# A change to a kernel

A Trainium2 kernel in Tile for eight cores. Each change is traced through the code before it is run; then its result is given, and at the end why.

## The inputs

From the reference program:

~~~python
D_MODEL = 1024
BATCH = 1
SEQ = 1024
DEPTH = 2
N_MIXERS = 2
N_LRU_LAYERS = (DEPTH + 1) // 2
N_SB_LAYERS = DEPTH // 2
LRU_HEADS = max(4, D_MODEL // 64)
LRU_BLOCK = max(16, (((4 * D_MODEL) // 3) // LRU_HEADS) // 16 * 16)
LRU_WIDTH = LRU_HEADS * LRU_BLOCK
LRU_C = 8.0
CONV_WIDTH = 4
SB_HEAD_DIM = 64
SB_HEADS = max(4, D_MODEL // SB_HEAD_DIM)
SB_WIDTH = SB_HEADS * SB_HEAD_DIM
Q_BLOCK = 128
RMS_EPS = 1e-6
kernel_name = "hybrid_rglru_stickbreaking_trunk"
_drawn_inputs = setup_float32
def setup_float32(seed: int = 0) -> dict:
    key = jax.random.key(0)
    ks = jax.random.split(key, 12)
    f32 = jnp.float32
    x = jax.random.normal(ks[0], (BATCH, SEQ, D_MODEL), f32)
    norm_g = 1.0 + 0.02 * jax.random.normal(ks[1], (DEPTH, D_MODEL), f32)
    final_norm_g = 1.0 + 0.02 * jax.random.normal(ks[2], (D_MODEL,), f32)
    lru_w_in = jax.random.normal(ks[3], (N_LRU_LAYERS, D_MODEL, 2 * LRU_WIDTH), f32) * D_MODEL ** -0.5
    lru_conv_w = jax.random.normal(ks[4], (N_LRU_LAYERS, CONV_WIDTH, LRU_WIDTH), f32) * CONV_WIDTH ** -0.5
    lru_conv_b = 0.01 * jax.random.normal(ks[5], (N_LRU_LAYERS, LRU_WIDTH), f32)
    lru_w_gates = jax.random.normal(ks[6], (N_LRU_LAYERS, LRU_HEADS, LRU_BLOCK, 2 * LRU_BLOCK), f32) * LRU_BLOCK ** -0.5
    lru_b_gates = 0.01 * jax.random.normal(ks[7], (N_LRU_LAYERS, LRU_HEADS, 2 * LRU_BLOCK), f32)
    u = jax.random.uniform(ks[8], (N_LRU_LAYERS, LRU_WIDTH), f32, minval=0.9, maxval=0.999)
    a0 = u ** (1.0 / LRU_C)
    lru_lambda = jnp.log(a0) - jnp.log1p(-a0)
    lru_w_out = jax.random.normal(ks[9], (N_LRU_LAYERS, LRU_WIDTH, D_MODEL), f32) * LRU_WIDTH ** -0.5
    sb_w_in = jax.random.normal(ks[10], (N_SB_LAYERS, D_MODEL, 4 * SB_WIDTH), f32) * D_MODEL ** -0.5
    sb_w_out = jax.random.normal(ks[11], (N_SB_LAYERS, SB_WIDTH, D_MODEL), f32) * SB_WIDTH ** -0.5
    return {"x": x, "norm_g": norm_g, "final_norm_g": final_norm_g,
            "lru_w_in": lru_w_in, "lru_conv_w": lru_conv_w, "lru_conv_b": lru_conv_b,
            "lru_w_gates": lru_w_gates, "lru_b_gates": lru_b_gates, "lru_lambda": lru_lambda,
            "lru_w_out": lru_w_out, "sb_w_in": sb_w_in, "sb_w_out": sb_w_out}
def setup_float32(seed=0):
    import zlib
    import numpy as np
    out = dict(_drawn_inputs(seed))
    spreads = {}
    factors = {'norm_g': 3.594, 'final_norm_g': 2.784, 'lru_b_gates': 8.0}
    for name, (base, spread) in spreads.items():
        noise = np.random.default_rng([zlib.crc32(name.encode()), seed]).standard_normal(out[name].shape)
        drawn = base * np.exp(spread * noise) if base else spread * noise
        out[name] = __import__('jax').numpy.asarray(drawn.astype(out[name].dtype))
    for name, factor in factors.items():
        out[name] = (out[name] * factor).astype(out[name].dtype)
    return out
def setup_inputs():
    return {k: jnp.asarray(v).astype(jnp.bfloat16) for k, v in setup_float32(0).items()}
~~~

## The kernel

This version passes the check below.

~~~python
from concourse import mybir
import concourse.bass as bass
BF = mybir.dt.bfloat16
F32 = mybir.dt.float32
AF = mybir.ActivationFunctionType
OP = mybir.AluOpType
GROUPS = [list(range(8))]
ALL = ("core_a", "core_b", "hbm")
EPS = 1e-6
BIG = 30000.0
def input_shard_spec():
    return {
        "lru_conv_w": (None, None, ALL),
        "lru_conv_b": (None, ALL),
        "lru_w_gates": (None, ALL, None, None),
        "lru_b_gates": (None, ALL, None),
        "lru_lambda": (None, ALL),
    }
def kernel(tc, ins, outs):
    nc = tc.nc
    V, S, G, T, SY = nc.vector, nc.scalar, nc.gpsimd, nc.tensor, nc.sync
    out = outs[0][0]
    x = ins["x"][0]
    from contextlib import ExitStack
    es = ExitStack()
    with es:
        wp = es.enter_context(tc.sbuf_pool(name="wp", bufs=1))
        wo1 = wp.tile([128, 10, 1024], BF, name="wo1")
        wo2 = wp.tile([128, 8, 1024], BF, name="wo2")
        sbw = wp.tile([128, 8, 512], BF, name="sbw")
        sbr = sbw
        h2T = [wp.tile([128, 8, 4, 128], BF, name=f"h2T{i}") for i in range(2)]
        rB = wp.tile([128, 8, 129], F32, name="rB")
        rbo = wp.tile([128, 129], F32, name="rbo")
        x2b = [wp.tile([128, 512], BF, name=f"x2b{i}") for i in range(2)]
        h2o = [wp.tile([128, 4, 128], BF, name=f"h2o{i}") for i in range(2)]
        xown = wp.tile([128, 1024], BF, name="xown")
        x2 = wp.tile([128, 1024], F32, name="x2")
        fg = wp.tile([128, 1024], BF, name="fg")
        ident = wp.tile([128, 128], BF, name="ident")
        identf = wp.tile([128, 128], F32, name="identf")
        negtri = wp.tile([128, 128], BF, name="negtri")
        selw = wp.tile([128, 255], BF, name="selw")
        ygr = wp.tile([128, 2, 5, 128], BF, name="ygr")
        ogr = wp.tile([128, 8, 128], BF, name="ogr")
        kA = wp.tile([128, 2, 1024], BF, name="kA")
        qA = wp.tile([128, 2, 1024], BF, name="qA")
        mhalf = wp.tile([128, 8], F32, name="mhalf")
        stat2 = wp.tile([128, 8], F32, name="stat2")
        prm = wp.tile([128, 28], F32, name="prm")
        prmb = wp.tile([128, 28], BF, name="prmb")
        lru = ExitStack()
        lp = lru.enter_context(tc.sbuf_pool(name="lp", bufs=1))
        pst = lru.enter_context(tc.psum_pool(name="pst", bufs=3))
        psm = lru.enter_context(tc.psum_pool(name="psm", bufs=5))
        xs = [lp.tile([128, 1024], BF, name=f"x{i}") for i in range(8)]
        xT = [lp.tile([128, 8, 512], BF, name=f"xT{i}") for i in range(2)]
        wir = [lp.tile([128, 8, 160], BF, name=f"wir{i}") for i in range(2)]
        rstdB = [lp.tile([128, 512], F32, name=f"rstdB{i}") for i in range(2)]
        xbs = [lp.tile([80, 1040], BF, name=f"xbs{i}") for i in range(2)]
        xc = [lp.tile([96, 1024], BF, name=f"xc{i}") for i in range(2)]
        wg = lp.tile([96, 2, 160], BF, name="wg")
        praw = [lp.tile([n, 128], BF, name=f"praw{i}") for i, n in enumerate((8, 2, 10, 8))]
        L = lp.tile([80, 2], F32, name="L")
        m4L = lp.tile([80, 2], F32, name="m4L")
        p2L = lp.tile([80, 2], F32, name="p2L")
        diag = lp.tile([80, 8, 80], BF, name="diag")
        ssq = [lp.tile([128, 4], F32, name=f"ssq{i}") for i in range(2)]
        rs = [lp.tile([128, 4], F32, name=f"rs{i}") for i in range(2)]
        yg = [lp.tile([80, 8, 128], BF, name=f"yg{i}") for i in range(2)]
        junk = lp.tile([128, 512], BF, name="junk")
        sqj = lp.tile([128, 1024], BF, name="sqj")
        def quad(name, dt):
            return [[lp.tile([80, 512], dt, name=f"{name}{h}{f}") for f in range(2)] for h in range(2)]
        thr, thi, av = quad("thr", F32), quad("thi", BF), quad("av", F32)
        Wv = thr
        gs, thg, sg, p1, qq = quad("gs", BF), quad("thg", BF), quad("sg", BF), quad("p1", BF), quad("qq", BF)
        hh, sW = quad("hh", BF), quad("sW", BF)
        def warm(n):
            pw = psm.tile([128, 512], F32, name="pw", tag="m")
            for _ in range(n):
                T.matmul(pw[:], lhsT=junk[:, 0:128], rhs=junk[:], start=True, stop=True)
        ms = ExitStack()
        ms.enter_context(tc.manual_schedule())
        V.memset(ident[:], 1.0)
        V.memset(praw[1][:], 0.0)
        V.memset(praw[2][:], 0.0)
        V.memset(junk[:], 0.0)
        S.dma_start(out=praw[1][0:2, 0:80], in_=ins["lru_lambda"][0].rearrange("(h p) -> h p", p=80))
        S.activation(L[:], junk[0:80, 0:2], AF.Softplus)
        for i in range(8):
            SY.dma_start(out=xs[i][:], in_=x[128 * i:128 * i + 128, :])
            if i == 3:
                SY.dma_start(out=praw[0][:], in_=ins["norm_g"][0].rearrange("(k p) -> k p", p=128))
                SY.dma_start(out=praw[2][0:8, 0:80], in_=ins["lru_conv_w"][0].rearrange("k (h p) -> (k h) p", p=80))
                SY.dma_start(out=praw[2][8:10, 0:80], in_=ins["lru_conv_b"][0].rearrange("(h p) -> h p", p=80))
        pid = G.partition_id()
        G.affine_select(out=ident[:], in_=ident[:], pattern=[[1, 128]], base=0, channel_multiplier=-1,
                        compare_op=OP.is_equal, fill=0.0)
        def load_wi(p):
            G.dma_start(out=wir[p][:], in_=ins["lru_w_in"][0][:, bass.ds(pid * 160 + 1280 * p, 160)].rearrange("(k p) c -> p k c", p=128))
        load_wi(0)
        SY.dma_start(out=praw[3][:], in_=ins["norm_g"][1].rearrange("(k p) -> k p", p=128))
        SY.dma_start(out=wg[0:80], in_=ins["lru_w_gates"][0].rearrange("h i o -> i h o"))
        SY.dma_start(out=wg[80:81], in_=ins["lru_b_gates"][0].unsqueeze(0))
        for R in range(8):
            SY.dma_start(out=wo1[16 * R:16 * R + 16],
                         in_=ins["lru_w_out"][0][R * 160:R * 160 + 160].rearrange("(b a) d -> a b d", a=16))
        G.memset(mhalf[:], -0.5)
        G.memset(xc[0][64:96], 1.0)
        G.memset(xc[1][64:96], 1.0)
        load_wi(1)
        def load_sbw(w):
            G.dma_start(out=sbr[:, :, 128 * w:128 * w + 128],
                        in_=ins["sb_w_in"][0][:, bass.ds(pid * 128 + 1024 * w, 128)].rearrange("(k p) c -> p k c", p=128))
        SY.dma_start(out=wo2[:], in_=ins["sb_w_out"][0].rearrange("(k p) d -> p k d", p=128))
        SY.dma_start(out=fg[:], in_=ins["final_norm_g"][:].unsqueeze(0).to_broadcast([128, 1024]))
        V.tensor_copy(identf[:], ident[:])
        V.memset(xbs[0][:, 0:3], 0.0)
        V.memset(xbs[1][:, 0:3], 0.0)
        V.memset(qA[:], 0.0)
        V.memset(selw[:], 0.0)
        V.memset(selw[:, 127:128], 1.0)
        V.memset(negtri[:], -1.0)
        warm(5)
        def rsqrt(dst, src, n):
            V.tensor_scalar(out=src, in0=src, scalar1=1.0 / 1024.0, scalar2=EPS, op0=OP.mult, op1=OP.add)
            G.tensor_tensor(out=dst, in0=src, in1=mhalf[:, 0:n], op=OP.pow)
        def SQ(i):
            S.activation(sqj[:], xs[i][:], AF.Square, accum_out=ssq[i // 4][:, i % 4:i % 4 + 1])
        def TR(i):
            pt = pst.tile([128, 8, 128], BF, name="pt")
            for k in range(8):
                T.transpose(pt[:, k], xs[i][:, 128 * k:128 * k + 128], ident[:])
            V.tensor_copy(xT[i // 4][:, :, 128 * (i % 4):128 * (i % 4) + 128], pt[:])
        def BC(hf):
            pb = psm.tile([128, 512], F32, name="pb", tag="m")
            for i in range(4):
                T.matmul(pb[:, 128 * i:128 * i + 128], lhsT=rs[hf][:, i:i + 1].to_broadcast([128, 128]),
                         rhs=identf[:], start=True, stop=True)
            V.tensor_copy(rstdB[hf][:], pb[:])
        def inproj(p, h, hf, bc=None, ps=None, ks=range(8)):
            if ps is None:
                ps = psm.tile([80, 512], F32, name="ps", tag="m")
            for k in ks:
                T.matmul(ps[:], lhsT=wir[p][:, k, 80 * h:80 * h + 80], rhs=xT[hf][:, k], start=(k == 0), stop=(k == 7))
                if bc is not None and k == 5:
                    BC(bc)
            return ps
        def XBE(ps, h, f):
            V.tensor_tensor(out=xbs[h][:, 3 + 512 * f:3 + 512 * f + 512], in0=ps[:], in1=rstdB[f][0:80], op=OP.mult)
        def CONV(h, f):
            pc = psm.tile([80, 512], F32, name="pc", tag="m")
            for k in range(4):
                T.matmul(pc[:], lhsT=diag[:, 2 * k + h], rhs=xbs[h][:, 512 * f + k:512 * f + k + 512], start=(k == 0), stop=(k == 3))
            V.tensor_scalar(out=xc[h][0:80, 512 * f:512 * f + 512], in0=pc[:], scalar1=prm[0:80, 18 + h:19 + h], scalar2=None, op0=OP.add)
        def GATES(h, f):
            t = slice(512 * f, 512 * f + 512)
            pr = psm.tile([80, 512], F32, name="pr", tag="m")
            T.matmul(pr[:], lhsT=wg[0:81, h, 0:80], rhs=xc[h][0:81, t], start=True, stop=True)
            pi = psm.tile([80, 512], F32, name="pi", tag="m")
            T.matmul(pi[:], lhsT=wg[0:81, h, 80:160], rhs=xc[h][0:81, t], start=True, stop=True)
            S.activation(thr[h][f][:], pr[:], AF.Tanh, scale=0.5)
            S.activation(thi[h][f][:], pi[:], AF.Tanh, scale=0.5)
            S.activation(av[h][f][:], thr[h][f][:], AF.Exp, scale=m4L[:, h:h + 1], bias=m4L[:, h:h + 1])
            S.activation(Wv[h][f][:], thr[h][f][:], AF.Tanh, scale=p2L[:, h:h + 1], bias=p2L[:, h:h + 1])
            G.tensor_scalar(out=thi[h][f][:], in0=thi[h][f][:], scalar1=1.0, scalar2=1.0, op0=OP.mult, op1=OP.add)
            G.tensor_tensor(out=p1[h][f][:], in0=thi[h][f][:], in1=xc[h][0:80, t], op=OP.mult)
        def SQRT(h, f):
            S.activation(sW[h][f][:], Wv[h][f][:], AF.Sqrt, scale=1.0 / 16.0)
        def QQ(h, f):
            V.scalar_tensor_tensor(out=qq[h][f][:], in0=av[h][f][:], scalar=1.0, in1=p1[h][f][:], op0=OP.add, op1=OP.mult)
        def SCAN(h, f):
            V.tensor_tensor(out=qq[h][f][:], in0=sW[h][f][:], in1=qq[h][f][:], op=OP.mult)
            V.tensor_tensor_scan(out=hh[h][f][:], data0=av[h][f][:], data1=qq[h][f][:],
                                 initial=(0.0 if f == 0 else hh[h][0][:, 511:512]), op0=OP.mult, op1=OP.add)
        def GE(pg, h, f):
            V.tensor_tensor(out=gs[h][f][:], in0=pg[:], in1=rstdB[f][0:80], op=OP.mult)
        def TG(h, f):
            S.activation(thg[h][f][:], gs[h][f][:], AF.Tanh, scale=0.5)
        def SG(h, f, eng):
            if eng is G:
                G.tensor_scalar(out=thg[h][f][:], in0=thg[h][f][:], scalar1=1.0, scalar2=1.0, op0=OP.mult, op1=OP.add)
                G.tensor_tensor(out=sg[h][f][:], in0=thg[h][f][:], in1=gs[h][f][:], op=OP.mult)
            else:
                V.scalar_tensor_tensor(out=sg[h][f][:], in0=thg[h][f][:], scalar=1.0, in1=gs[h][f][:], op0=OP.add, op1=OP.mult)
        def YG(h, f):
            V.tensor_tensor(out=yg[h][:].rearrange("p s t -> p (s t)")[:, 512 * f:512 * f + 512], in0=hh[h][f][:], in1=sg[h][f][:], op=OP.mult)
        def fold(p, ks=range(8)):
            for k in ks:
                V.tensor_scalar(out=wir[p][:, k], in0=wir[p][:, k], scalar1=prm[:, k:k + 1], scalar2=None, op0=OP.mult)
        def small(i, n, lo):
            pp = psm.tile([128, n], BF, name="pp", tag="m")
            T.transpose(pp[:], praw[i][:], ident[0:n, 0:n])
            V.tensor_copy(prm[:, lo:lo + n], pp[:])
            V.tensor_copy(prmb[:, lo:lo + n], pp[:])
        for i in range(4):
            SQ(i)
            TR(i)
            if i == 0:
                small(1, 2, 8)
                S.activation(L[:], prm[0:80, 8:10], AF.Softplus, scale=-1.0)
        small(0, 8, 0)
        warm(1)
        fold(0, range(5))
        rsqrt(rs[0][:], ssq[0][:], 4)
        fold(0, range(5, 8))
        for i in range(4, 8):
            SQ(i)
        G.dma_start(out=xown[:], in_=x[bass.ds(pid * 128, 128), :])
        for w in range(3):
            load_sbw(w)
        V.tensor_scalar(out=m4L[:], in0=L[:], scalar1=-4.0, scalar2=None, op0=OP.mult)
        V.tensor_scalar(out=p2L[:], in0=L[:], scalar1=2.0, scalar2=None, op0=OP.mult)
        x00 = inproj(0, 0, 0)
        small(2, 10, 10)
        V.tensor_tensor(out=diag[:], in0=ident[0:80, 0:80].unsqueeze(1).to_broadcast([80, 8, 80]),
                        in1=prmb[0:80, 10:18].unsqueeze(2).to_broadcast([80, 8, 80]), op=OP.mult)
        BC(0)
        XBE(x00, 0, 0)
        TR(4)
        TR(5)
        TR(6)
        CONV(0, 0)
        rsqrt(rs[1][:], ssq[1][:], 4)
        load_sbw(3)
        TR(7)
        GATES(0, 0)
        G.affine_select(out=negtri[:], in_=negtri[:], pattern=[[-1, 128]], base=0, channel_multiplier=1,
                        compare_op=OP.is_gt, fill=0.0)
        for h in range(2):
            rows = slice(64, 128) if h == 0 else slice(0, 64)
            G.memset(kA[rows, h], -1.0)
            G.affine_select(out=kA[rows, h].rearrange("p (j s) -> p j s", s=128),
                            in_=kA[rows, h].rearrange("p (j s) -> p j s", s=128),
                            pattern=[[-1, 8], [0, 128]], base=0, channel_multiplier=1,
                            compare_op=OP.is_gt, fill=0.0)
        SQRT(0, 0)
        x01 = inproj(0, 0, 1, 1)
        fold(1)
        XBE(x01, 0, 1)
        x10 = inproj(0, 1, 0)
        QQ(0, 0)
        CONV(0, 1)
        XBE(x10, 1, 0)
        SCAN(0, 0)
        x11 = inproj(0, 1, 1, ks=range(4))
        GATES(0, 1)
        SQRT(0, 1)
        inproj(0, 1, 1, ps=x11, ks=range(4, 8))
        CONV(1, 0)
        XBE(x11, 1, 1)
        QQ(0, 1)
        g00 = inproj(1, 0, 0, ks=range(4))
        GATES(1, 0)
        CONV(1, 1)
        inproj(1, 0, 0, ps=g00, ks=range(4, 8))
        GATES(1, 1)
        GE(g00, 0, 0)
        SCAN(0, 1)
        TG(0, 0)
        SG(0, 0, G)
        SQRT(1, 0)
        SQRT(1, 1)
        QQ(1, 0)
        g01 = inproj(1, 0, 1)
        GE(g01, 0, 1)
        TG(0, 1)
        g10 = inproj(1, 1, 0)
        QQ(1, 1)
        GE(g10, 1, 0)
        TG(1, 0)
        SG(0, 1, G)
        SG(1, 0, G)
        YG(0, 0)
        SCAN(1, 0)
        g11 = inproj(1, 1, 1)
        GE(g11, 1, 1)
        TG(1, 1)
        SCAN(1, 1)
        YG(0, 1)
        with tc.collective(replica_groups=GROUPS, shared_outs=[ygr[:]], sems=2) as cc:
            n0 = cc.remote_dma_broadcast_einops(ygr[:, 0], yg[0][:], remote_sem=cc.sems[0],
                                                rearrange="R (b a) S t -> S (R a) b t", sizes={"a": 16})
            SG(1, 1, V)
            YG(1, 0)
            YG(1, 1)
            cc.wait_inc(cc.sems[0], n0, acquire=[ygr[:, 0]])
            po = [psm.tile([128, 512], F32, name="po", tag="m") for _ in range(2)]
            for n in range(2):
                for j in range(5):
                    T.matmul(po[n][:], lhsT=ygr[:, 0, j], rhs=wo1[:, j, 512 * n:512 * n + 512], start=(j == 0), stop=False)
            warm(14)
            n1 = cc.remote_dma_broadcast_einops(ygr[:, 1], yg[1][:], remote_sem=cc.sems[1],
                                                rearrange="R (b a) S t -> S (R a) b t", sizes={"a": 16})
            cc.wait_inc(cc.sems[1], n1, acquire=[ygr[:, 1]])
        small(3, 8, 20)
        for k in range(8):
            V.tensor_scalar(out=sbw[:, k], in0=sbr[:, k], scalar1=prm[:, 20 + k:21 + k], scalar2=None, op0=OP.mult)
        with tc.collective(replica_groups=GROUPS, shared_outs=[h2T[0][:], h2T[1][:], rB[:]], sems=3) as cc:
            pts = []
            for n in range(2):
                t = slice(512 * n, 512 * n + 512)
                for j in range(5, 10):
                    T.matmul(po[n][:], lhsT=ygr[:, 1, j - 5], rhs=wo1[:, j, t], start=False, stop=(j == 9))
                V.tensor_tensor(out=x2b[n][:], in0=po[n][:], in1=xown[:, t], op=OP.add)
            na = [0, 0]
            for n in range(2):
                t = slice(512 * n, 512 * n + 512)
                pt = pst.tile([128, 4, 128], BF, name="pt2", tag="pt")
                for k in range(4):
                    T.transpose(pt[:, k], x2b[n][:, 128 * k:128 * k + 128], ident[:])
                S.copy(h2o[n][:], pt[:])
                V.tensor_tensor(out=x2[:, t], in0=po[n][:], in1=xown[:, t], op=OP.add)
                na[n] = cc.remote_dma_broadcast_einops(h2T[n][:], h2o[n][:], remote_sem=cc.sems[n], repeat="R p k t -> S p R k t")
            for n in range(2):
                t = slice(512 * n, 512 * n + 512)
                S.activation(sqj[:, t], x2[:, t], AF.Square, accum_out=stat2[:, n:n + 1])
            V.tensor_tensor(out=stat2[:, 2:3], in0=stat2[:, 0:1], in1=stat2[:, 1:2], op=OP.add)
            rsqrt(rbo[:, 128:129], stat2[:, 2:3], 1)
            pb = psm.tile([128, 128], F32, name="pb2", tag="m")
            T.matmul(pb[:], lhsT=rbo[:, 128:129].to_broadcast([128, 128]), rhs=identf[:], start=True, stop=True)
            V.tensor_copy(rbo[:, 0:128], pb[:])
            nr = cc.remote_dma_broadcast_einops(rB[:], rbo[:], remote_sem=cc.sems[2], repeat="R p t -> S p R t")
            warm(10)
            lru.close()
            ap = es.enter_context(tc.sbuf_pool(name="ap", bufs=1))
            ar = es.enter_context(tc.sbuf_pool(name="ar", bufs=4))
            pm = es.enter_context(tc.psum_pool(name="pm", bufs=4))
            pz = es.enter_context(tc.psum_pool(name="pz", bufs=2))
            sq2 = ap.tile([128, 1024], BF, name="sq2")
            qP = ap.tile([128, 1024], BF, name="qP")
            kP = ap.tile([128, 1024], BF, name="kP")
            vT = ap.tile([128, 8, 128], BF, name="vT")
            sgt = ap.tile([128, 1024], BF, name="sgt")
            gt = ap.tile([128, 1024], BF, name="gt")
            tg = ap.tile([128, 1024], BF, name="tg")
            og = ap.tile([128, 8, 128], BF, name="og")
            def proj(w, c, half, ps=None):
                if ps is None:
                    ps = pm.tile([128, 512], F32, name="pq", tag="mm")
                for k in range(4):
                    T.matmul(ps[:], lhsT=sbw[:, 4 * half + k, 128 * w:128 * w + 128], rhs=h2T[half][:, 4 * c:4 * c + 4, k, :],
                             start=(half == 0 and k == 0), stop=(half == 1 and k == 3))
                return ps
            def rBc(c):
                return rB[:, 4 * c:4 * c + 4, 0:128]
            def c4(ap_):
                return ap_.rearrange("p (r t) -> p r t", t=128)
            def evq(ps, c):
                V.scalar_tensor_tensor(out=c4(qP[:, 512 * c:512 * c + 512]), in0=c4(ps[:]), scalar=0.125, in1=rBc(c), op0=OP.mult, op1=OP.mult)
            def evk(ps, c):
                V.tensor_tensor(out=c4(kP[:, 512 * c:512 * c + 512]), in0=c4(ps[:]), in1=rBc(c), op=OP.mult)
            cc.wait_inc(cc.sems[0], na[0], acquire=[h2T[0][:]])
            q = [proj(0, 0, 0), None]
            kk = [proj(1, 0, 0), None]
            q[1], kk[1] = proj(0, 1, 0), proj(1, 1, 0)
            cc.wait_inc(cc.sems[1], na[1], acquire=[h2T[1][:]])
            cc.wait_inc(cc.sems[2], nr, acquire=[rB[:]])
        def pad(c):
            for h in range(2):
                r = slice(64 * h, 64 * h + 64)
                t = slice(512 * c, 512 * c + 512)
                V.tensor_copy(qA[r, h, t], qP[r, t])
                V.tensor_copy(kA[r, h, t], kP[r, t])
        for c in range(2):
            proj(0, c, 1, q[c])
            evq(q[c], c)
            proj(1, c, 1, kk[c])
            evk(kk[c], c)
        blist = [(c, j) for c in range(2) for j in range(4 * c + 4)]
        blocks = {}
        def geom(c, j):
            lo = max(128 * j, 512 * c)
            return lo, 512 * (c + 1) - lo
        def phase1(c, j):
            lo, w = geom(c, j)
            z = pz.tile([128, 2, 512], F32, name="z", tag="z")
            for h in range(2):
                r = slice(64 * h, 64 * h + 64)
                T.matmul(z[:, h, 0:w], lhsT=kP[r, 128 * j:128 * j + 128], rhs=qP[r, lo:lo + w], start=True, stop=True)
            spf = ap.tile([128, 2, w], F32, name=f"spf{c}_{j}")
            sp = ap.tile([128, 2, w], BF, name=f"sp{c}_{j}")
            S.activation(spf[:], z[:, :, 0:w], AF.Softplus)
            if 128 * j >= 512 * c:
                G.affine_select(out=sp[:, :, 0:128], in_=spf[:, :, 0:128], pattern=[[0, 2], [1, 128]], base=0,
                                channel_multiplier=-1, compare_op=OP.is_gt, fill=0.0)
                G.affine_select(out=spf[:, :, 0:128], in_=spf[:, :, 0:128], pattern=[[0, 2], [1, 128]], base=0,
                                channel_multiplier=-1, compare_op=OP.is_gt, fill=BIG)
                if w > 128:
                    V.tensor_copy(sp[:, :, 128:w], spf[:, :, 128:w])
            else:
                G.tensor_copy(sp[:], spf[:])
            blocks[c, j] = (spf, sp)
        pR = {}
        def rsum(c, j):
            lo, w = geom(c, j)
            if c not in pR:
                pR[c] = pm.tile([128, 512], F32, name="pR", tag="mm")
            for h in range(2):
                o = 64 - 64 * h
                T.matmul(pR[c][o:o + 32, 512 - w:512], lhsT=selw[:, 127 - j:159 - j], rhs=blocks[c, j][1][:, h],
                         start=(j == 0), stop=(j == 4 * c + 3))
        def rput(c):
            for h in range(2):
                o = 64 - 64 * h
                V.tensor_copy(qA[o:o + 32, h, 512 * c:512 * c + 512], pR[c][o:o + 32])
        pv = {}
        def vproj(R):
            if R % 4 == 0:
                pv[R // 4] = pm.tile([128, 4, 128], F32, name="pv", tag="mm")
            for k in range(8):
                T.matmul(pv[R // 4][:, R % 4], lhsT=h2T[k // 4][:, R, k % 4, :], rhs=sbw[:, k, 256:384], start=(k == 0), stop=(k == 7))
            if R % 4 == 3:
                V.tensor_tensor(out=vT[:, R - 3:R + 1], in0=pv[R // 4][:], in1=rB[:, R - 3:R + 1, 128:129].to_broadcast([128, 4, 128]), op=OP.mult)
        def gproj(c):
            ps = proj(3, c, 0)
            proj(3, c, 1, ps)
            V.tensor_tensor(out=c4(gt[:, 512 * c:512 * c + 512]), in0=c4(ps[:]), in1=rBc(c), op=OP.mult)
        for j in range(4):
            phase1(0, j)
        pad(0)
        phase1(1, 0)
        vproj(0)
        vproj(1)
        phase1(1, 1)
        rsum(0, 0)
        rsum(0, 1)
        vproj(2)
        phase1(1, 2)
        rsum(0, 2)
        rsum(0, 3)
        rput(0)
        vproj(3)
        phase1(1, 3)
        pad(1)
        rsum(1, 0)
        vproj(4)
        phase1(1, 4)
        rsum(1, 1)
        vproj(5)
        phase1(1, 5)
        rsum(1, 2)
        vproj(6)
        phase1(1, 6)
        rsum(1, 3)
        vproj(7)
        phase1(1, 7)
        pav = {}
        def scores(c, j):
            lo, w = geom(c, j)
            spf, sp = blocks[c, j]
            z = pz.tile([128, 2, 512], F32, name="z2", tag="z")
            for h in range(2):
                T.matmul(z[:, h, 0:w], lhsT=kA[:, h, 128 * j:128 * j + 128], rhs=qA[:, h, lo:lo + w], start=True, stop=False)
                T.matmul(z[:, h, 0:w], lhsT=negtri[:], rhs=sp[:, h], start=False, stop=True)
            V.tensor_tensor(out=spf[:], in0=z[:, :, 0:w], in1=spf[:], op=OP.subtract)
            att = ar.tile([128, 2, 512], BF, name="att")
            S.activation(att[:, :, 0:w], spf[:], AF.Exp)
            blocks[c, j] = att
        def av_(c, j):
            lo, w = geom(c, j)
            if c not in pav:
                pav[c] = pm.tile([128, 512], F32, name="pav", tag="mm")
            for h in range(2):
                T.matmul(pav[c][64 * h:64 * h + 64, 512 - w:512], lhsT=vT[:, j, 64 * h:64 * h + 64], rhs=blocks[c, j][:, h, 0:w],
                         start=(j == 0), stop=(j == 4 * c + 3))
        def ogout(c):
            V.scalar_tensor_tensor(out=og[:].rearrange("p s t -> p (s t)")[:, 512 * c:512 * c + 512], in0=pav[c][:], scalar=0.5,
                                   in1=sgt[:, 512 * c:512 * c + 512], op0=OP.mult, op1=OP.mult)
        def gate(c):
            t = slice(512 * c, 512 * c + 512)
            S.activation(tg[:, t], gt[:, t], AF.Tanh, scale=0.5)
            V.scalar_tensor_tensor(out=sgt[:, t], in0=tg[:, t], scalar=1.0, in1=gt[:, t], op0=OP.add, op1=OP.mult)
        scores(0, 0)
        rsum(1, 4)
        rsum(1, 5)
        scores(0, 1)
        gproj(0)
        rsum(1, 6)
        rsum(1, 7)
        rput(1)
        scores(0, 2)
        av_(0, 0)
        scores(0, 3)
        av_(0, 1)
        gproj(1)
        gate(0)
        av_(0, 2)
        gate(1)
        scores(1, 0)
        av_(0, 3)
        ogout(0)
        scores(1, 1)
        for j in range(8):
            av_(1, j)
            if j + 2 < 8:
                scores(1, j + 2)
        ogout(1)
        with tc.collective(replica_groups=GROUPS, shared_outs=[ogr[:]], sems=1) as cc:
            n = cc.remote_dma_broadcast_einops(ogr[:], og[:], remote_sem=cc.sems[0], rearrange="R p S t -> S p R t")
            cc.wait_inc(cc.sems[0], n, acquire=[ogr[:]])
        x3 = ap.tile([128, 1024], F32, name="x3")
        ob = ap.tile([128, 1024], BF, name="ob")
        oall = ap.tile([128, 8, 1024], BF, name="oall")
        for n in range(2):
            po = pm.tile([128, 512], F32, name="po2", tag="mm")
            for j in range(8):
                T.matmul(po[:], lhsT=ogr[:, j], rhs=wo2[:, j, 512 * n:512 * n + 512], start=(j == 0), stop=(j == 7))
            V.tensor_tensor(out=x3[:, 512 * n:512 * n + 512], in0=po[:], in1=x2[:, 512 * n:512 * n + 512], op=OP.add)
            S.activation(sq2[:, 512 * n:512 * n + 512], x3[:, 512 * n:512 * n + 512], AF.Square, accum_out=stat2[:, 4 + n:5 + n])
        V.tensor_tensor(out=stat2[:, 6:7], in0=stat2[:, 4:5], in1=stat2[:, 5:6], op=OP.add)
        rsqrt(stat2[:, 7:8], stat2[:, 6:7], 1)
        V.scalar_tensor_tensor(out=ob[:], in0=x3[:], scalar=stat2[:, 7:8], in1=fg[:], op0=OP.mult, op1=OP.mult)
        with tc.collective(replica_groups=GROUPS, shared_outs=[oall[:]], sems=1) as cc:
            n = cc.remote_dma_broadcast_einops(oall[:], ob[:], remote_sem=cc.sems[0], repeat="R p d -> S p R d")
            cc.wait_inc(cc.sems[0], n, acquire=[oall[:]])
        SY.dma_start(out=out[:, :].rearrange("(r p) d -> p r d", p=128), in_=oall[:])
        ms.close()
~~~

## The check

Each version is built for the chip and then run in the instruction-level simulator with its race detector on. The run must end, and the outputs must be finite and agree with the reference within bounds. A version can fail by a data race, a semaphore race, a deadlock, NaN or inf, wrong values, a read of memory that it has not written, or a refusal by the build. The simulator fills memory that was never written with NaN and refuses most reads of bytes that still belong to an earlier tile. Tile gives a tile its slot at its first write; tiles of one tag take their slots in the order in which the code first writes them, while other ready work may be reordered; a deadlock over slots is found when the kernel is built. The race detector takes semaphore waits and drains, with what follows from them, as order. Queue order serves between TensorE's matmuls and transposes, except in the row-tile case below; on another engine it does not order a compute instruction's write after an earlier compute instruction's read, whatever the distance. It also counts as data races, when nothing orders them, two engines on one PSUM bank and 32-partition quadrant, reads included; two matmuls from different row tiles of one tiling mode into one bank and quadrant; and two Pool instructions in which different Q7 cores both read or both write the same 16 partitions, the cores being counted from each operand's start partition. A wait on an engine's compute instruction covers its earlier compute instructions. Most reads of SBUF or PSUM bytes last written under another tensor's name are refused, padding included.

## Change 1, to the kernel above

~~~diff
--- before.py
+++ after.py
@@ -1,5 +1,11 @@
 from concourse import mybir
 import concourse.bass as bass
+from concourse.libnrt import (
+    TRN2_NUM_CORES_PER_NODE,
+    PhysicalAddress,
+    get_dma_mask_from_physical,
+    logical_to_physical_core_id,
+)
 BF = mybir.dt.bfloat16
 F32 = mybir.dt.float32
 AF = mybir.ActivationFunctionType
@@ -186,6 +192,11 @@
                 V.scalar_tensor_tensor(out=sg[h][f][:], in0=thg[h][f][:], scalar=1.0, in1=gs[h][f][:], op0=OP.add, op1=OP.mult)
         def YG(h, f):
             V.tensor_tensor(out=yg[h][:].rearrange("p s t -> p (s t)")[:, 512 * f:512 * f + 512], in0=hh[h][f][:], in1=sg[h][f][:], op=OP.mult)
+        def foldsb(k, eng):
+            if eng is S:
+                S.mul(sbw[:, k], sbr[:, k], prm[:, 20 + k:21 + k])
+            else:
+                V.tensor_scalar(out=sbw[:, k], in0=sbr[:, k], scalar1=prm[:, 20 + k:21 + k], scalar2=None, op0=OP.mult)
         def fold(p, ks=range(8)):
             for k in ks:
                 V.tensor_scalar(out=wir[p][:, k], in0=wir[p][:, k], scalar1=prm[:, k:k + 1], scalar2=None, op0=OP.mult)
@@ -236,8 +247,9 @@
                             pattern=[[-1, 8], [0, 128]], base=0, channel_multiplier=1,
                             compare_op=OP.is_gt, fill=0.0)
         SQRT(0, 0)
+        fold(1)
         x01 = inproj(0, 0, 1, 1)
-        fold(1)
+        small(3, 8, 20)
         XBE(x01, 0, 1)
         x10 = inproj(0, 1, 0)
         QQ(0, 0)
@@ -251,6 +263,8 @@
         CONV(1, 0)
         XBE(x11, 1, 1)
         QQ(0, 1)
+        foldsb(0, V)
+        foldsb(1, V)
         g00 = inproj(1, 0, 0, ks=range(4))
         GATES(1, 0)
         CONV(1, 1)
@@ -259,44 +273,47 @@
         GE(g00, 0, 0)
         SCAN(0, 1)
         TG(0, 0)
-        SG(0, 0, G)
-        SQRT(1, 0)
-        SQRT(1, 1)
-        QQ(1, 0)
-        g01 = inproj(1, 0, 1)
-        GE(g01, 0, 1)
-        TG(0, 1)
-        g10 = inproj(1, 1, 0)
-        QQ(1, 1)
-        GE(g10, 1, 0)
-        TG(1, 0)
-        SG(0, 1, G)
-        SG(1, 0, G)
-        YG(0, 0)
-        SCAN(1, 0)
-        g11 = inproj(1, 1, 1)
-        GE(g11, 1, 1)
-        TG(1, 1)
-        SCAN(1, 1)
-        YG(0, 1)
         with tc.collective(replica_groups=GROUPS, shared_outs=[ygr[:]], sems=2) as cc:
+            SG(0, 0, G)
+            SQRT(1, 0)
+            SQRT(1, 1)
+            foldsb(4, S)
+            foldsb(5, S)
+            foldsb(6, S)
+            foldsb(7, S)
+            QQ(1, 0)
+            foldsb(2, V)
+            foldsb(3, V)
+            g01 = inproj(1, 0, 1)
+            GE(g01, 0, 1)
+            TG(0, 1)
+            g10 = inproj(1, 1, 0)
+            QQ(1, 1)
+            GE(g10, 1, 0)
+            TG(1, 0)
+            SG(0, 1, G)
+            YG(0, 0)
+            SCAN(1, 0)
+            g11 = inproj(1, 1, 1)
+            GE(g11, 1, 1)
+            TG(1, 1)
+            SCAN(1, 1)
+            YG(0, 1)
             n0 = cc.remote_dma_broadcast_einops(ygr[:, 0], yg[0][:], remote_sem=cc.sems[0],
                                                 rearrange="R (b a) S t -> S (R a) b t", sizes={"a": 16})
+            cc.wait_inc(cc.sems[0], n0, acquire=[ygr[:, 0]])
+            SG(1, 0, V)
+            YG(1, 0)
             SG(1, 1, V)
-            YG(1, 0)
             YG(1, 1)
-            cc.wait_inc(cc.sems[0], n0, acquire=[ygr[:, 0]])
+            warm(10)
             po = [psm.tile([128, 512], F32, name="po", tag="m") for _ in range(2)]
             for n in range(2):
                 for j in range(5):
                     T.matmul(po[n][:], lhsT=ygr[:, 0, j], rhs=wo1[:, j, 512 * n:512 * n + 512], start=(j == 0), stop=False)
-            warm(14)
             n1 = cc.remote_dma_broadcast_einops(ygr[:, 1], yg[1][:], remote_sem=cc.sems[1],
                                                 rearrange="R (b a) S t -> S (R a) b t", sizes={"a": 16})
             cc.wait_inc(cc.sems[1], n1, acquire=[ygr[:, 1]])
-        small(3, 8, 20)
-        for k in range(8):
-            V.tensor_scalar(out=sbw[:, k], in0=sbr[:, k], scalar1=prm[:, 20 + k:21 + k], scalar2=None, op0=OP.mult)
         with tc.collective(replica_groups=GROUPS, shared_outs=[h2T[0][:], h2T[1][:], rB[:]], sems=3) as cc:
             pts = []
             for n in range(2):
@@ -322,7 +339,7 @@
             T.matmul(pb[:], lhsT=rbo[:, 128:129].to_broadcast([128, 128]), rhs=identf[:], start=True, stop=True)
             V.tensor_copy(rbo[:, 0:128], pb[:])
             nr = cc.remote_dma_broadcast_einops(rB[:], rbo[:], remote_sem=cc.sems[2], repeat="R p t -> S p R t")
-            warm(10)
+            warm(5)
             lru.close()
             ap = es.enter_context(tc.sbuf_pool(name="ap", bufs=1))
             ar = es.enter_context(tc.sbuf_pool(name="ar", bufs=4))
@@ -417,35 +434,37 @@
             ps = proj(3, c, 0)
             proj(3, c, 1, ps)
             V.tensor_tensor(out=c4(gt[:, 512 * c:512 * c + 512]), in0=c4(ps[:]), in1=rBc(c), op=OP.mult)
-        for j in range(4):
-            phase1(0, j)
+        phase1(0, 0)
+        vproj(0)
+        phase1(0, 1)
+        vproj(1)
+        phase1(0, 2)
+        phase1(0, 3)
+        vproj(2)
+        phase1(1, 0)
+        vproj(3)
         pad(0)
-        phase1(1, 0)
-        vproj(0)
-        vproj(1)
         phase1(1, 1)
         rsum(0, 0)
         rsum(0, 1)
-        vproj(2)
+        vproj(4)
         phase1(1, 2)
         rsum(0, 2)
         rsum(0, 3)
         rput(0)
-        vproj(3)
+        vproj(5)
         phase1(1, 3)
         pad(1)
         rsum(1, 0)
-        vproj(4)
         phase1(1, 4)
         rsum(1, 1)
-        vproj(5)
+        vproj(6)
         phase1(1, 5)
         rsum(1, 2)
-        vproj(6)
         phase1(1, 6)
-        rsum(1, 3)
         vproj(7)
         phase1(1, 7)
+        rsum(1, 3)
         pav = {}
         def scores(c, j):
             lo, w = geom(c, j)
@@ -472,48 +491,79 @@
             t = slice(512 * c, 512 * c + 512)
             S.activation(tg[:, t], gt[:, t], AF.Tanh, scale=0.5)
             V.scalar_tensor_tensor(out=sgt[:, t], in0=tg[:, t], scalar=1.0, in1=gt[:, t], op0=OP.add, op1=OP.mult)
-        scores(0, 0)
-        rsum(1, 4)
-        rsum(1, 5)
-        scores(0, 1)
-        gproj(0)
-        rsum(1, 6)
-        rsum(1, 7)
-        rput(1)
-        scores(0, 2)
-        av_(0, 0)
-        scores(0, 3)
-        av_(0, 1)
-        gproj(1)
-        gate(0)
-        av_(0, 2)
-        gate(1)
-        scores(1, 0)
-        av_(0, 3)
-        ogout(0)
-        scores(1, 1)
-        for j in range(8):
-            av_(1, j)
-            if j + 2 < 8:
-                scores(1, j + 2)
-        ogout(1)
+        oall = ap.tile([128, 7, 1024], BF, name="oall")
+        x3 = ap.tile([128, 1024], F32, name="x3")
+        ob = [ap.tile([128, 512], BF, name=f"ob{n}") for n in range(2)]
+        sr = ap.tile([128, 2], F32, name="sr")
+        epst = ap.tile([128, 1], F32, name="epst")
         with tc.collective(replica_groups=GROUPS, shared_outs=[ogr[:]], sems=1) as cc:
+            scores(0, 0)
+            rsum(1, 4)
+            rsum(1, 5)
+            scores(0, 1)
+            gproj(0)
+            rsum(1, 6)
+            rsum(1, 7)
+            rput(1)
+            scores(0, 2)
+            av_(0, 0)
+            scores(0, 3)
+            av_(0, 1)
+            gproj(1)
+            scores(1, 0)
+            av_(0, 2)
+            av_(0, 3)
+            gate(0)
+            scores(1, 1)
+            ogout(0)
+            gate(1)
+            scores(1, 2)
+            for j in range(8):
+                av_(1, j)
+                if j + 3 < 8:
+                    scores(1, j + 3)
+                if j == 0:
+                    G.memset(oall[:], 0.0)
+                    G.memset(epst[:], EPS)
+            ogout(1)
+            S.activation(sr[:, 0:1], epst[:], AF.Sqrt)
             n = cc.remote_dma_broadcast_einops(ogr[:], og[:], remote_sem=cc.sems[0], rearrange="R p S t -> S p R t")
             cc.wait_inc(cc.sems[0], n, acquire=[ogr[:]])
-        x3 = ap.tile([128, 1024], F32, name="x3")
-        ob = ap.tile([128, 1024], BF, name="ob")
-        oall = ap.tile([128, 8, 1024], BF, name="oall")
+        pw = pm.tile([128, 512], F32, name="pw", tag="mm")
+        for _ in range(6):
+            T.matmul(pw[:], lhsT=negtri[:], rhs=sq2[:, 0:512], start=True, stop=True)
+        with tc.collective(replica_groups=GROUPS, shared_outs=[oall[:]], sems=2) as cc:
+            for n in range(2):
+                t = slice(512 * n, 512 * n + 512)
+                po = pm.tile([128, 512], F32, name="po2", tag="mm")
+                for j in range(8):
+                    T.matmul(po[:], lhsT=ogr[:, j], rhs=wo2[:, j, t], start=(j == 0), stop=(j == 7))
+                V.tensor_tensor(out=x3[:, t], in0=po[:], in1=x2[:, t], op=OP.add)
+                S.activation(sq2[:, t], x3[:, t], AF.Square, accum_out=stat2[:, 4 + n:5 + n])
+                V.tensor_tensor(out=x3[:, t], in0=x3[:, t], in1=fg[:, t], op=OP.mult)
+            V.tensor_tensor(out=stat2[:, 6:7], in0=stat2[:, 4:5], in1=stat2[:, 5:6], op=OP.add)
+            S.activation(sr[:, 0:1], stat2[:, 6:7], AF.Sqrt, bias=epst[:], scale=1.0 / 1024.0)
+            V.reciprocal(sr[:, 1:2], sr[:, 0:1])
+            for n in range(2):
+                t = slice(512 * n, 512 * n + 512)
+                V.tensor_scalar(out=ob[n][:], in0=x3[:, t], scalar1=sr[:, 1:2], scalar2=None, op0=OP.mult)
+            for n in range(2):
+                t = slice(512 * n, 512 * n + 512)
+                for arm in tc.SwitchCoreId([mybir.EngineType.Pool], n=TRN2_NUM_CORES_PER_NODE):
+                    rank = arm.logical % 8
+                    first = arm.logical - rank
+                    phys = [logical_to_physical_core_id(first + r, arm.node_id_4, trn_type="TRN2") for r in range(8)]
+                    masks = [get_dma_mask_from_physical(p, phys[0]) for p in phys]
+                    if rank == 0:
+                        if n == 0:
+                            cc.wait_entry_barrier(synchronizes=[oall[:]])
+                        cc.wait_inc(cc.sems[n], sum(bin(m).count("1") for m in masks[1:]), acquire=[oall[:, :, t]])
+                    else:
+                        pa = PhysicalAddress.from_phys(phys[0], node_id=arm.node_id_4)
+                        cc.remote_dma(oall[:, rank - 1, t], ob[n][:], remote_sem=cc.sems[n], pid=pa.pnc, routing_id=pa.rid,
+                                      dma_engine_mask=masks[rank])
         for n in range(2):
-            po = pm.tile([128, 512], F32, name="po2", tag="mm")
-            for j in range(8):
-                T.matmul(po[:], lhsT=ogr[:, j], rhs=wo2[:, j, 512 * n:512 * n + 512], start=(j == 0), stop=(j == 7))
-            V.tensor_tensor(out=x3[:, 512 * n:512 * n + 512], in0=po[:], in1=x2[:, 512 * n:512 * n + 512], op=OP.add)
-            S.activation(sq2[:, 512 * n:512 * n + 512], x3[:, 512 * n:512 * n + 512], AF.Square, accum_out=stat2[:, 4 + n:5 + n])
-        V.tensor_tensor(out=stat2[:, 6:7], in0=stat2[:, 4:5], in1=stat2[:, 5:6], op=OP.add)
-        rsqrt(stat2[:, 7:8], stat2[:, 6:7], 1)
-        V.scalar_tensor_tensor(out=ob[:], in0=x3[:], scalar=stat2[:, 7:8], in1=fg[:], op0=OP.mult, op1=OP.mult)
-        with tc.collective(replica_groups=GROUPS, shared_outs=[oall[:]], sems=1) as cc:
-            n = cc.remote_dma_broadcast_einops(oall[:], ob[:], remote_sem=cc.sems[0], repeat="R p d -> S p R d")
-            cc.wait_inc(cc.sems[0], n, acquire=[oall[:]])
-        SY.dma_start(out=out[:, :].rearrange("(r p) d -> p r d", p=128), in_=oall[:])
+            t = slice(512 * n, 512 * n + 512)
+            SY.dma_start(out=out[0:128, t], in_=ob[n][:])
+            SY.dma_start(out=out[128:1024, t].rearrange("(r p) d -> p r d", p=128), in_=oall[:, :, t])
         ms.close()
~~~

### Trace

1. The hunks, in the diff's order.
 - Import hunk: four names from `concourse.libnrt`.
 - `foldsb(k, eng)`: scales `sbw[:, k]` in place by `prm[:, 20+k]`, on S or V.
 - `fold(1)` goes before `x01`, and `small(3, 8, 20)` goes after it (psm tag "m", `prm` columns 20..27).
 - `foldsb(0..1, V)` go before `g00`.
 - The first collective opens before `SG(0, 0, G)`. S folds 4..7 and V folds 2..3. `SG(1, 0)` goes from G to V, after the first wait. `warm(10)` goes before `po`. The old fold block is removed.
 - `warm(10)` becomes `warm(5)`.
 - `vproj`, `pad(0)` and `rsum(1,3)` are reordered (pm tag "mm", pz tag "z").
 - The tail: `oall` becomes 7 rows, `ob` becomes two halves, `sr` and `epst` are new, scores run three ahead (`ar`, 4 slots), six `pw` matmuls read `negtri` and `sq2`, the final gather goes to rank 0 under `SwitchCoreId`, and there are four output DMAs.

2. `foldsb`: are its operands written and legal? `prm[:, 20:28]` comes from `small(3, 8, 20)`, whose source `praw[3]` is loaded by `SY.dma_start(out=praw[3][:], ...)`. The `sbw` columns come from `load_sbw(0..2)`, traced before `x00`, and `load_sbw(3)`, traced before `TR(7)`. Both precede `foldsb(0, V)`. `S.mul` takes a `[128,1]` fp32 scale in SBUF, and the Trainium skill's ScalarE page allows a per-partition pointer scale. Every k of 0..7 is covered once: 0,1 on V, 4..7 on S, 2,3 on V. The first reader is `proj` in the second collective, which is later. This closes.

3. Does moving `fold(1)` before `x01` starve anything? It writes `wir[1]`, which `load_wi(1)` filled and which `g00` first reads. `x01` reads `wir[0]`. V then runs the folds, the BC copy inside `x01`, and the copies of `small(3)`. In tag "m" with 5 slots, the order is `pc`, `pr`, `pi` (CONV, GATES 0,0), `x01`, `pb`, then `pp`. `pp` waits for `pc`, which is read by CONV's `tensor_scalar`, traced earlier. No cycle.

4. First collective: can a core wait for something that its peer sends only after its own wait? `n0` is sent after `YG(0, 1)`, then comes `wait_inc(cc.sems[0], n0, ...)`; `n1` is sent after it. Each core's `n0` takes its data only from `yg[0]`, which is local: `YG(0, 0)` and `YG(0, 1)`, with sg[0][0] and sg[0][1] from G's `SG(0, 0, G)` and `SG(0, 1, G)`, both before the wait. `SG(1, 0, V)` reads thg/gs[1][0] from `TG(1, 0)` and `GE(g10, 1, 0)`, both earlier, and writes sg[1][0], which `YG(0, 0)` and `YG(0, 1)` do not read, so nothing in yg[0] needs it. `ygr` has no earlier user. PSUM: `warm` takes one "m" slot, then `po` takes two; all earlier "m" tiles have readers traced earlier. The po groups keep `start=(j == 0)` and close at j==9 in the next collective. This closes.

5. Phase order on tag "mm" (4 slots): q0, kk0, q1, kk1, then pv0 at `vproj(0)`, pR0 at `rsum(0,0)`, pv1 at `vproj(4)`, pR1 at `rsum(1,0)`. q and kk are released by `evq` and `evk`, traced before `phase1(0, 0)`. pv0 is read at `vproj(3)`, pR0 at `rput(0)`, pv1 at `vproj(7)`, and pR1 at `rput(1)`. gproj(0) takes pv0's slot, pav0 takes pR0's, gproj(1) takes pv1's, and pav1 takes gproj(0)'s. Each release is traced before the new tile.
 Does a vproj `start` clear another open group? The groups in one pv bank run their eight k back to back, and other groups lie in other tiles. `rsum(1,3)` after `phase1(1, 7)` still precedes `rsum(1,4)`. `pad(0)` still precedes `scores(0, 0)`. No fault.

6. `att` slots (4): (0,0)=s0, (0,1)=s1, (0,2)=s2, (0,3)=s3 after `av_(0, 0)`. `scores(1, 0)` takes s0. `av_(0, 1)`, `av_(0, 2)` and `av_(0, 3)` precede `scores(1, 1)`=s1 and `scores(1, 2)`=s2. In the loop, j=0 has `av_(1, 0)` and then (1,3)=s3. j=3 has `av_(1,3)` and then (1,6) in the slot of (1,2), already freed by `av_(1,2)`. At j=5 no score follows, since 8 is not below 8. `gate(0)` precedes `ogout(0)`, and `gate(1)` precedes `ogout(1)`. No slot cycle.

7. The `pw` matmuls after the third collective:
 `T.matmul(pw[:], lhsT=negtri[:], rhs=sq2[:, 0:512], start=True, stop=True)`.
 `negtri` was written by V.memset and G.affine_select. Who has written `sq2[:, 0:512]` by then? `sq2 = ap.tile([128, 1024], BF, name="sq2")` is only a declaration. The accesses to the name over the whole kernel: `S.activation(sq2[:, t], x3[:, t], AF.Square, ...)` in the next collective, and this read. The square in the h2 collective writes `sqj`, which belongs to `lp`. `gate` writes `tg` and `sgt`, `phase1` writes `spf` and `sp`, and the new memsets cover `oall` and `epst` only.

8. Could the later Square come first? It reads `x3`, which comes from `po2`, whose matmuls on the same TensorE queue follow the `pw` matmuls in the code. The read is traced first, so no dependency makes it follow a later write, and the kernel is under `tc.manual_schedule()`. The tile gets its slot at its first write, and here no write precedes the read. `ap` was opened after `lru.close()`, so its bytes are either fresh or left over from an `lp` tile such as `xs` or `xT`. In either case, `sq2` holds nothing of its own. The former version had `sq2` only as a write target, so this is a new read. It happens on all cores and on every schedule.

9. Would the failure count as NaN instead? `pw` is never read by another instruction, so a NaN product would not reach an output. The read itself is the event: never-written memory, or bytes under another tensor's name.

10. The remaining tail. `epst` is memset by G in loop j=0, before `S.activation(sr[:, 0:1], epst[:], AF.Sqrt)`. `sr[:, 1:2]` is written by the reciprocal before use. The in-place `x3` multiply by `fg` follows the Square, a write after read between S and V that Tile tracks. `oall` is 7×1024 bf16, indices rank-1 = 0..6, and is memset before the entry barrier of its collective. Rank 0's wait is the sum of the mask bits of ranks 1..7, one semaphore per half. How `remote_dma` counts against the mask is not shown here. Output rows 0..127 come from `ob` and 128..1023 from 7 blocks of `oall`. SBUF falls from 4096+2048+16384 bytes to 4096+2048+14336 plus two small tiles.

11. Weighing: steps 2 to 6 close, and the tail of step 10 has no shown fault and, from `po2` on, lies after the `pw` matmuls. The read of `sq2` in step 7 is certain on every schedule and is met before that part of the tail. The forecast is a read of memory never written under its name. The residual doubt is whether the builder reports a tile read before its first write in another form.

Verdict before the run: it reads memory that it has not written, or goes out of bounds (chance of passing: 3 in 100).

### Result

The version read memory that it had not written, or went out of bounds.

~~~text
concourse.bass_interp.WorkerFailure: Worker process crashed during simulation: 1 (exit code 1), 2 (exit code 1), 3 (exit code 1), 4 (exit code 1), 5 (exit code 1), 6 (exit code 1), 7 (exit code 1), 8 (exit code 1)
Worker 1 raised RuntimeError: Attempt to read data for sbuf tensor sq2_684 (id: 107) accessed memory that's potentially conflicting with
- x0_132 (line 62, id: 32)
(The other workers' errors are in this exception's `raised`, and on stderr.)
~~~

## Trying a fix

Step 7 found this fault: the `pw` matmuls read `sq2[:, 0:512]` before any Square writes it. The message names `sq2_684`, whose bytes conflict with `x0_132`, the `lp` tile `xs[0]`. The filler needs a written bf16 operand; `gate(0)` has already filled `sgt[:, 0:512]`.

~~~diff
--- before.py
+++ after.py
@@ -532,5 +532,5 @@
         pw = pm.tile([128, 512], F32, name="pw", tag="mm")
         for _ in range(6):
-            T.matmul(pw[:], lhsT=negtri[:], rhs=sq2[:, 0:512], start=True, stop=True)
+            T.matmul(pw[:], lhsT=negtri[:], rhs=sgt[:, 0:512], start=True, stop=True)
         with tc.collective(replica_groups=GROUPS, shared_outs=[oall[:]], sems=2) as cc:
             for n in range(2):
~~~

`gate(0)` writes all 512 columns of `sgt` on 128 partitions before the `pw` matmuls, and nothing rewrites them afterwards. Shape, dtype, slot use and SBUF total stay the same, and `sq2` is again only written. The new read adds a dependency on an earlier V write, so no cycle arises. The remaining risk is a fault hidden in the final gather to rank 0, whose arms and entry barrier had not been reached. Chance of passing: 87 in 100.

The patched version passed the check.

The pass confirms that the read of `sq2` was the fault and that the final gather to rank 0 agrees in the simulator; the patched version was not run on a chip. The patch cures: `sgt[:, 0:512]` is written before `pw` reads it. It gives up nothing of the change, since all six filler matmuls stay. By the code, `kP[:, 0:512]`, written by `evk(kk[0], 0)`, would serve as well; that was not run.

## Why change 1 failed

The rule, from the check and the message, is that most reads of bytes last written under another tensor's name are refused, this matmul's read of `sq2` among them. In the earlier kernel `sq2` was only an output of the Square, so no read of it existed.

On a chip the operand would be stale `x` values of an earlier tile. `pw` is read by no instruction, so from the code no output value would change; only the checker objects.

The trace in hindsight. Step 7 decided it, with step 8 fixing the order. The result settles step 8's open choice between fresh bytes and leftovers of an `lp` tile: they were leftovers, of one of the `xs` tiles step 8 named. It also settles step 11's doubt about the form of the report. The patched version's pass settles in the simulator what step 10 left open, the count of `remote_dma` against the mask. In the failing run nothing that needs `po2` was reached, since those matmuls follow the `pw` matmuls on TensorE. Step 4 overstates one detail: the `pw` tiles of the earlier `warm(5)` and `warm(1)`, also of tag "m", have no reader at all; nothing turned on it.

To carry over. When a change adds a read, even by filler matmuls whose result is discarded, check that the bytes it reads have a write to that tile traced before it; a tile that serves only as a scratch output has no contents before its first write, and its slot may be a closed pool's bytes.
